# A change to a kernel

A Trainium2 kernel in raw Bass. Each change is traced through the code before it is run; then its result is given, and at the end why.

## The inputs

From the reference program:

~~~python
D_MODEL = 1024
BATCH = 1
SEQ = 1024
DEPTH = 1
GRID_W = 64
HEAD_DIM = 64
D_MIX = D_MODEL
A_HEADS = 8
A_KV_HEADS = 2
B_HEADS = 8
A_WIDTH = A_HEADS * HEAD_DIM
A_KV_WIDTH = A_KV_HEADS * HEAD_DIM
B_WIDTH = B_HEADS * HEAD_DIM
SPLITS = (A_WIDTH, A_KV_WIDTH, A_KV_WIDTH, A_WIDTH, B_WIDTH, B_WIDTH, B_WIDTH, B_WIDTH)
D_IN = sum(SPLITS)
Q_BLOCK = 128
AXIS_DIM = HEAD_DIM // 2
ROPE_PAIRS = AXIS_DIM // 2
ROPE_THETA = 10000.0
NA_KH = 8
NA_KW = 16
NA_COL_BLOCK = 16
NA_BAND = NA_COL_BLOCK + NA_KW
EPS = 1e-6
A_HEAD_DIM = 64
A_WIDTH_2 = A_HEADS * A_HEAD_DIM
DECAY_LORA = 64
ICLR_LORA = 64
DECAY_SCALE = 0.6065306597
GN_EPS = 64e-5
QK_NOPE_DIM = 64
QK_ROPE_DIM = 32
V_HEAD_DIM = 64
Q_LORA_RANK = 256
KV_LORA_RANK = 128
B_WIDTH_2 = B_HEADS * V_HEAD_DIM
NORM_EPS = 1e-6
N_BRANCHES = 2
SHIFT_COLS = 3 * A_WIDTH_2 + DECAY_LORA + ICLR_LORA
IN_COLS = SHIFT_COLS + A_WIDTH_2 + Q_LORA_RANK + KV_LORA_RANK + QK_ROPE_DIM + B_WIDTH_2 + N_BRANCHES * D_MODEL
def setup_inputs(seed=0):
    out = dict(first_inputs(seed))
    for name, value in second_inputs(seed + 1).items():
        if name != "x":
            out[name + "_2"] = value
    return out
def setup_inputs(seed=0):
    import zlib
    import numpy as np
    out = dict(_drawn_inputs(seed))
    spreads = {}
    factors = {'norm_gain': 8.0,
     'q_norm_a': 8.0,
     'k_norm_a': 8.0,
     'na_rpb': 8.0,
     'b_gate_2': 8.0,
     'k_k_2': 49.144,
     'gn_bias_2': 58.593,
     'g_q_2': 8.0,
     'g_kv_2': 7.947,
     'w0_2': 3.376,
     'w_decay_up_2': 6.012,
     'w_iclr_up_2': 2.888,
     'k_a_2': 8.0,
     'gn_gain_2': 8.0}
    for name, (base, spread) in spreads.items():
        noise = np.random.default_rng([zlib.crc32(name.encode()), seed]).standard_normal(out[name].shape)
        drawn = base * np.exp(spread * noise) if base else spread * noise
        out[name] = __import__('jax').numpy.asarray(drawn.astype(out[name].dtype))
    for name, factor in factors.items():
        out[name] = (out[name] * factor).astype(out[name].dtype)
    return out
~~~

## The kernel

This version passes the check below. Parts that the changes do not touch are left out, as marked.

~~~python
from contextlib import ExitStack
import numpy as np
import concourse.bass as bass
from concourse import mybir
F = mybir.dt.float32
R = mybir.dt.float32r
I32 = mybir.dt.int32
ALU = mybir.AluOpType
ACT = mybir.ActivationFunctionType
X = mybir.AxisListType.X
KB = 1024
T = 1024
D = 1024
NT = 8
NEG = -1.0e30
DECAY = 0.6065306597
C_ID, C_CAUS, C_BLK, C_BLKM = 0, 128, 256, 384
# ... lines 18 to 29 left out
def constants():
# ... lines 31 to 33 left out
    c[:, C_CAUS:C_CAUS + 128] = np.where(p[None, :] <= p[:, None], 0.0, NEG)
# ... lines 35 to 56 left out
    c[:, C_COS:C_COS + 512] = np.cos(ang).reshape(8, 128, 64).transpose(1, 0, 2).reshape(128, 512)
    c[:, C_SIN:C_SIN + 512] = (np.sin(ang) * sign).reshape(8, 128, 64).transpose(1, 0, 2).reshape(128, 512)
    c[:, C_RST:C_RST + 1024] = (np.arange(T) % 64 != 0)[None]
    return c.astype(np.float32)
class Event:
    tables_known = False
    def __init__(self, sem, engine=None, step=1):
        self.sem, self.engine, self.step, self.n, self.at = sem, engine, step, 0, {}
    def up(self, key):
        self.n += self.step
        self.mark(key)
        if self.engine is not None:
            self.engine.last = (self.sem, self.n)
        return self.step
    def mark(self, key):
        if Event.tables_known and self.at[key] != self.n:
            raise ValueError(key)
        self.at[key] = self.n
# ... lines 75 to 89 left out
class Waits:
    def __init__(self, engine):
        self.engine, self.seen = engine, {}
    def wait_ge(self, sem, value):
        if Event.tables_known and value and self.seen.get(id(sem), 0) < value:
            self.seen[id(sem)] = value
            self.engine.wait_ge(sem, value)
def bc(ap, dim, n):
    shape = list(ap.shape)
    shape.insert(dim, n)
    return ap.unsqueeze(dim).to_broadcast(shape)
def tile128(i):
    return slice(128 * i, 128 * i + 128)
def half512(half):
    return slice(512 * half, 512 * half + 512)
def build(nc, a, out):
    ctx = ExitStack()
    with ctx:
# ... lines 108 to 111 left out
        def landing(name):
            return event("d_" + name, None, 16)
        BASE = nc.sbuf_base + (-nc.sbuf_base) % 32
        count = [0]
        def sb(shape, dt, offset):
            count[0] += 1
            return nc.alloc_sbuf_tensor_at(f"t{count[0]}", shape, dt, offset=BASE + offset)
# ... lines 119 to 125 left out
        def psum(key):
            return banks[where.get(key, 0)]
        RA, RW, RC, RS, W0 = 0, 64 * KB, 104 * KB, 108 * KB, 114 * KB
        AH = sb([128, 8, T], R, RA)
        AL = sb([128, 8, T], R, RA + 32 * KB)
        WST = sb([128, 2048], F, RW)
        WHI = [sb([128, 2048], R, RW + (8 + 8 * i) * KB) for i in range(2)]
        WLO = [sb([128, 2048], R, RW + (24 + 8 * i) * KB) for i in range(2)]
        CST = sb([128, C_END], F, RC)
        VT = sb([128, 128], F, RS)
        VTR = sb([128, 128], F, RS + 512)
        STAT = sb([128, 512], F, RS + 1024)
        POSI = sb([8, 128], I32, RS + 3072)
        HALF = sb([128, 128], F, RS + 3584)
        NMX = sb([128, 16], F, RS + 4096)
        RSM = sb([128, 16], F, RS + 4160)
        RIN = sb([128, 16], F, RS + 4224)
        XS = [sb([128, D], F, W0 + (4 * i if i < 4 else 24 + 4 * i) * KB) for i in range(NT)]
        JUNK = sb([128, D], F, W0 + 56 * KB)
        GAIN1 = sb([128, D], F, W0 + 60 * KB)
        MIXA = sb([128, 8, 512], F, W0)
        QKV = sb([128, 8, 768], F, W0 + 16 * KB)
        QT = sb([128, 4, T], R, W0 + 40 * KB)
        KTS = [sb([128, 2, T], R, W0 + o * KB) for o in (56, 83)]
        PB = [sb([128, T], F, W0 + (64 + 4 * i) * KB) for i in range(2)]
        COS = sb([128, 8, 64], F, W0 + 64 * KB)
        SIN = sb([128, 8, 64], F, W0 + 66 * KB)
        GT = sb([128, 640], F, W0 + 68 * KB)
        TMP = sb([128, 512], F, W0 + 71 * KB)
        ROT = [sb([128, 2, 256], F, W0 + (73 + 2 * z) * KB) for z in range(2)]
        PTA = [[t_.rearrange("p (k c) -> p k c", c=256) for t_ in (hi_, lo_)]
# ... lines 157 to 162 stand in the diff
        QH, QL, KH, KL = (sb([128, T], R, W0 + (32 + 4 * i) * KB) for i in range(4))
        VBAND = sb([128, 16, 128], F, W0 + 48 * KB)
        GBP = sb([128, 8, 128], F, W0 + 56 * KB)
        BIAS = [sb([128, 2, 3, 384], F, W0 + (60 + 9 * i) * KB) for i in range(2)]
        PBN = [[sb([128, 384], F, W0 + 78 * KB + 1536 * (2 * i + s)) for s in range(2)] for i in range(3)]
        GSC = [sb([128, 128], F, W0 + 87 * KB + 512 * i) for i in range(2)]
        VGS = [sb([128, 256], F, W0 + (88 + i) * KB) for i in range(4)]
        GTT = [sb([128, 128], F, W0 + 92 * KB + 512 * i) for i in range(2)]
        TG = [sb([128, 128], F, RS + 4928 + 512 * i) for i in range(2)]
        XN = sb([128, 8, D], F, W0)
        XR = sb([128, 8, D], F, W0 + 32 * KB)
        FG = sb([128, D], F, W0 + 64 * KB)
        JK2 = sb([128, D], F, W0 + 68 * KB)
        GAIN2 = sb([128, D], F, W0 + 72 * KB)
        WHI.append(sb([128, 2048], R, W0 + 76 * KB))
        WLO.append(sb([128, 2048], R, W0 + 84 * KB))
        STG = [sb([128, T], F, W0 + 4 * i * KB) for i in range(3)]
        WA = sb([128, T], F, W0 + 12 * KB)
        LW = sb([128, 512], F, W0 + 16 * KB)
        RST = sb([128, 512], F, W0 + 18 * KB)
        KA1 = sb([128, 4], F, W0 + 20 * KB)
        S2 = sb([128, 2, 64], F, W0 + 20 * KB + 512)
        CD = DECAY
        TU, CU_, MP = 256, 4, 2
        NU = 16
        class Slot:
            def __init__(self, n):
                self.n, self.at = n, W0 + (21 + 37 * n) * KB
                self.FR, self.FK, self.FV = (self.buf([128, TU + 1]) for _ in range(3))
                self.AR, self.BK = self.buf([128, 2, CU_, 64]), self.buf([128, CU_, 2, 64])
                self.BON, self.YT, self.ZAT = (self.buf([128, TU]) for _ in range(3))
# ... lines 194 to 239 left out
        def cst(col, n):
            return CST[:, col:col + n]
        ident = cst(C_ID, 128)
        def mask(col, n):
            return bc(cst(col, 64), 1, n)
        def vec(name, k=0):
# ... lines 246 to 250 left out
        band_d = dram("band_bias", [8, 16, 3, 15, 32])
        bias_d = dram("tile_bias", [8, 2, 128, 1152])
# ... lines 253 to 264 left out
        for c in (512, 0, 256, 768, 1024):
            wplan.append(([w1[:, c:c + 256]], 8, 256))
        for h in range(4):
            for c in ((2304, 2816), (1280, 1792)):
                wplan.append(([w1[:, c_ + 128 * h:c_ + 128 * h + 128] for c_ in c], 8, 256))
        for c in range(0, 1024, 256):
            wplan.append(([wo1[:, c:c + 256]], 8, 256))
        TILES = [("f", 12), ("f", 0), ("f", 4), ("f", 8), ("z", 0), ("f", 1), ("f", 5), ("f", 9), ("f", 2), ("f", 6),
                 ("f", 10), ("z", 1), ("f", 3), ("f", 7), ("f", 11), ("z", 2), ("z", 3)] + [("b", n) for n in range(4)] + [("g", n) for n in range(16)]
        first_col = dict(f=0, z=1664, b=2592, g=3104)
        PAIRS = [TILES[n:n + 2] for n in range(0, len(TILES), 2)]
        wplan.append(([w2[:, 2176:2432]], 8, 256))
        wplan.append(([w2[:, 2432:2592]], 8, 160))
        for pair in PAIRS:
            cols = [first_col[kind] + 128 * n for kind, n in pair]
            wplan.append(([w2[:, c:c + 128] for c in cols], 8, 128 * len(pair)))
        UKV = len(wplan)
        wplan.append(([a["w_ukv_2"]], 1, 1024))
        wplan.append(([a["w_uq_2"]], 2, 768))
        MERGES = [(br, n + m) for n in (0, 2) for br in (1, 0) for m in range(2)]
        for br, n in MERGES:
            wplan.append(([a[("w_out_a_2", "w_out_b_2")[br]][:, 256 * n:256 * n + 256]], 4, 256))
        for c in range(0, 1024, 256):
            wplan.append(([a["w_o_2"][:, c:c + 256]], 8, 256))
        def wsize(b):
            return wplan[b][1] * wplan[b][2]
        def wlast(b):
            return (wsize(b) - 1) // 512
        OUT1 = 13
        def wslot(b):
            return 2 if b == OUT1 + 3 else (b + (b > OUT1 + 3)) % 2
        def wbefore(b):
# ... lines 297 to 304 stand in the diff
        d_vgs = [landing(f"vgs{n}") for n in range(4)]
        d_fg, d_rst, d_lw, d_kr, d_zt, d_gp = (landing(n) for n in ("fg", "rst", "lw", "kr", "zt", "gp"))
        d_cn = [landing(f"cn{n}") for n in range(2)]
        d_stage = [landing(f"stage{i}") for i in range(3)]
        d_f = [[landing(f"{m}{n}") for m in ("fr", "fk", "fv")] for n in range(2)]
        d_za = [landing(f"za{n}") for n in range(2)]
        d_y = [landing(f"y{n}") for n in range(2)]
        d_ga = [landing(f"ga{n}") for n in range(2)]
        d_ya = [landing(f"ya{n}") for n in range(4)]
        def by(engine, *those):
            return [event(n, engine) for n in those]
        dense_mm, tile_tr, vec_tr, head_tr, score_mm, prob_tr, value_mm, out_mm = by(
            PE, "dense_mm", "tile_tr", "vec_tr", "head_tr", "score_mm", "prob_tr", "value_mm", "out_mm")
        prep_mm, turn_tr, gram_mm, inv_mm, plan_mm, chain_mm, norm_mm, lat_tr = by(
            PE, "prep_mm", "turn_tr", "gram_mm", "inv_mm", "plan_mm", "chain_mm", "norm_mm", "lat_tr")
        w_hi, square, tile_hi, qkv_out, rope_sq, gate_a, split_hi, head_q, prob, prob_hi, value_hi, value_t = by(
            ACTE, "w_hi", "square", "tile_hi", "qkv_out", "rope_sq", "gate_a", "split_hi", "head_q", "prob", "prob_hi", "value_hi", "value_t")
        qk_hi, v_out, g_out, dense_out, prep_a, inv_a, plan_a, norm_a, lat_a, merge_a = by(
            ACTE, "qk_hi", "v_out", "g_out", "dense_out", "prep_a", "inv_a", "plan_a", "norm_a", "lat_a", "merge_a")
        w_lo_v, norm_v, tile_lo, rope_v, gain_v, split_lo, head_k, top, prob_lo, attn_v, pos_v, vec_v, value_lo = by(
            DVE, "w_lo_v", "norm_v", "tile_lo", "rope_v", "gain_v", "split_lo", "head_k", "top", "prob_lo", "attn_v", "pos_v", "vec_v", "value_lo")
        qk_lo, mixed_v, resid_v, prep_v, gram_v, inv_v, plan_v, chain_v, norm2_v, lat_v, merge_v = by(
            DVE, "qk_lo", "mixed_v", "resid_v", "prep_v", "gram_v", "inv_v", "plan_v", "chain_v", "norm2_v", "lat_v", "merge_v")
        half_p, w_lo, power_p, rope_p, zero_p, prep_p, lat_p, band_lo = by(
            POOL, "half_p", "w_lo", "power_p", "rope_p", "zero_p", "prep_p", "lat_p", "band_lo")
        EARLY = (0, 1, 2, 3, OUT1 - 1, OUT1, OUT1 + 1, UKV - 1, *range(UKV + 2 + len(MERGES), len(wplan) - 1))
        class Weights:
            def __init__(self, fetch=None, part=None, left=None):
                self.b, self.ready, self.coming, self.ticks = -1, 0, None, [0, 0]
                self.fetch, self.part, self.left = fetch, part, left
            def fetch_next(self):
                n = self.ready + (self.coming is not None)
                if n < len(wplan) and self.coming is None:
# ... lines 338 to 340 left out
            def split(self, rest):
                if self.coming is None:
# ... lines 343 to 363 left out
            def tick(self, products):
                self.ticks[0] += products
                while self.coming is not None and self.coming[0] <= self.b + (2 if self.b == OUT1 + 1 else 1) and self.ticks[0] >= 20 + 9 * self.ticks[1]:
# ... lines 367 to 418 left out
        class Interleave:
# ... lines 420 to 433 left out
            def units_all(self):
# ... lines 435 to 437 left out
                while flows:
                    steps = [next(f, None) for f in flows]
                    flows = [f for f, us in zip(flows, steps) if us is not None]
                    if len(flows) == 1:
                        next(self.late, None)
                    self.fill(sum(us for us in steps if us is not None) + (0.7 if len(flows) == 1 else 0))
# ... lines 444 to 494 left out
        def pe_program(e, w):
# ... lines 496 to 506 left out
            wt = Weights(left=lambda b: dense_mm.mark(("block", b)))
# ... lines 508 to 515 left out
            def product(dst, lefts, rights, key, ready=None):
                n = len(lefts)
                for k in range(n):
# ... lines 519 to 521 left out
                    e.matmul(dst, lh, rh, start=k == 0, stop=False)
                    e.matmul(dst, lh, rl, start=False, stop=False)
                    m = e.matmul(dst, ll, rh, start=False, stop=k == n - 1)
                m.then_inc(dense_mm.sem, dense_mm.up(key))
            def by_tokens(dst, i, hi, lo, kt, key, acts=(AH, AL), ready=None):
                product(dst, [(acts[0][:, k, tile128(i)], acts[1][:, k, tile128(i)]) for k in range(kt)],
                        [(hi[:, k, :], lo[:, k, :]) for k in range(kt)], key, ready)
            def by_columns(dst, c, half, hi, lo, kt, key, acts=(AH, AL), ready=None):
                product(dst, [(hi[:, k, tile128(c)], lo[:, k, tile128(c)]) for k in range(kt)],
                        [(acts[0][:, k, half512(half)], acts[1][:, k, half512(half)]) for k in range(kt)], key, ready)
            def turn_tile(phase, i, src):
                for g in range(2):
                    key = (phase, i, g)
                    ps = bank(key, ALL, (tile_hi, key), (tile_lo, key))
                    for k in range(4):
                        m = e.transpose(ps[:, tile128(k)], src[:, 512 * g + 128 * k:512 * g + 128 * k + 128], ident)
# ... lines 538 to 541 left out
            w.wait_ge(*d_cst["all"])
# ... lines 543 to 581 left out
            def paired(P, scores, values, pbuf, tbuf, otbuf, between=None):
# ... lines 583 to 600 left out
                def outputs(p):
# ... lines 602 to 604 left out
                    for s in range(2):
                        m = e.matmul(ob[:, 64 * s:64 * s + 64], otbuf[:, tile128(s)], cst(C_I64, 64), start=True, stop=True)
# ... lines 607 to 632 left out
            def between_a(n):
# ... lines 634 to 644 left out
                elif n == 7:
                    w.wait_ge(*d_vec["all"])
                    w.wait_ge(*pos_v["pos"])
                    ps = bank_at("vec", 7, (vec_v, "vec"))
                    m = e.transpose(ps[:, 0:128], VTR[:, :], ident)
                    m.then_inc(vec_tr.sem, vec_tr.up("vec"))
# ... lines 651 to 701 left out
            for p in range(4):
                hi, lo = enter()
                for x, (what, half) in enumerate(QK):
                    ps = bank_at(("band", what, p, half), (0, 1, 7, 2)[x], (qk_hi, (what, p, half)), (qk_lo, (what, p, half)))
# ... lines 706 to 750 left out
            def dense(il):
                for what, key, k in dense_walk(il, wt):
                    if what == "pause":
                        yield
                    elif what == "mm":
# ... lines 756 to 771 left out
                        if key[0] == "c":
                            i = 4 * key[2] + key[3]
                            dst = ps[:, 0:wplan[b][2]]
                            (lh, ll), (rh, rl) = (AH[:, k, tile128(i)], AL[:, k, tile128(i)]), (hi[:, k, :], lo[:, k, :])
                        else:
                            dst = ps
                            (lh, ll), (rh, rl) = ((hi[:, k, tile128(key[2])], lo[:, k, tile128(key[2])]),
                                                  (AH[:, k, half512(key[3])], AL[:, k, half512(key[3])]))
                        e.matmul(dst, lh, rh, start=k == 0, stop=False)
                        e.matmul(dst, lh, rl, start=False, stop=False)
                        m = e.matmul(dst, ll, rh, start=False, stop=k == 7)
# ... lines 783 to 785 left out
            def unit(il, u):
# ... lines 787 to 798 left out
                def head_sums(sq, ready, key):
                    ps = mine(key, (norm2_v, (u, key, "mean")))
                    w.wait_ge(*ready)
                    for m in range(MP):
                        i = e.matmul(ps[:, 2 * m:2 * m + 2], sq[:, tile128(m)], cst(C_ONE2, 2), start=True, stop=True)
# ... lines 804 to 814 left out
                for p0, name in ((0, "decay"), (64, "rate")):
                    ps = mine(name, (prep_a, (u, name)))
                    w.wait_ge(*d_lw["all"])
# ... lines 818 to 830 left out
                def turn(name, src, *ready):
# ... lines 832 to 834 left out
                    for m in range(MP):
                        s = AR[:, 0, 2 * m:2 * m + 2, :].rearrange("p c t -> p (c t)") if name == "a" else src[:, tile128(m)]
# ... lines 837 to 846 left out
                m = e.matmul(ps[:, 0:TU], cst(C_BLK, 128), TM[:, :], start=True, stop=True)
# ... lines 848 to 962 left out
                m = e.matmul(ps[:, 0:TU], cst(C_BLKM, 128), S.YT[:, :], start=True, stop=True)
# ... lines 964 to 1026 left out
            def latent_scores(n):
# ... lines 1028 to 1036 left out
                if h:
                    w.wait_ge(*d_kr["all"])
# ... lines 1039 to 1119 left out
        def act_program(e, w):
            def part(b, p):
                o = slice(512 * p, min(512 * p + 512, wsize(b)))
                w.wait_ge(*d_w[b])
                if wbefore(b) is not None:
# ... lines 1125 to 1138 left out
            def norm_square(phase, i, src, junk, c0):
                w.wait_ge(*ACTE.last or (None, 0))
                e.activation(junk, src, ACT.Square, accum_out=STAT[:, c0 + i:c0 + i + 1]).then_inc(square.sem, square.up((phase, i)))
# ... lines 1142 to 1175 left out
            def split_keys(kv, i):
# ... lines 1177 to 1179 left out
                e.activation(KS[:, 0:2, :].bitcast(R), bc(QKV[:, i, 512 + 64 * kv:576 + 64 * kv], 1, 2), ACT.Copy).then_inc(
# ... lines 1181 to 1296 left out
            for p in range(4):
                wt.enter()
                for x, (what, half) in enumerate(QK):
                    wt.tick(24)
                    w.wait_ge(*dense_mm[what, p, half])
                    if what == "q":
                        e.activation(banded(QH[:, half512(half)]), by_band(psum(("band", what, p, half))), ACT.Copy).then_inc(
                            qk_hi.sem, qk_hi.up((what, p, half)))
                    else:
                        e.activation(KH[:, half512(half)], psum(("band", what, p, half)), ACT.Copy, scale=0.125).then_inc(qk_hi.sem, qk_hi.up((what, p, half)))
# ... lines 1307 to 1361 left out
            def dense(il):
                for what, key, k in dense_walk(il, wt):
                    if what == "pause":
                        yield
                    elif what == "out":
                        if key == ("c", 1, 0, 2):
                            for t, dst in enumerate((SINT, COST)):
                                w.wait_ge(*lat_v["angle", t])
                                e.activation(dst[:, :, :], dst[:, :, :], ACT.Sin).then_inc(lat_a.sem, lat_a.up(("sin", t)))
# ... lines 1371 to 1382 left out
            def unit(il, u):
# ... lines 1384 to 1398 left out
                w.wait_ge(*vec_v["vec"])
                for name, dst, bias in (("decay", SG, "w0"), ("rate", AI, "a0")):
                    w.wait_ge(*prep_mm[u, name])
                    e.activation(dst[:, :], psum((u, name))[:, 0:TU], ACT.Sigmoid, bias=vec(bias, j)).then_inc(prep_a.sem, prep_a.up((u, name)))
# ... lines 1403 to 1437 left out
                def blocks_out(key, dst):
                    w.wait_ge(*inv_mm[u, key])
                    pv = psum((u, key))[:, 0:64 * CU_].rearrange("p (x c) -> p x c", x=CU_)
                    e.activation(dst, pv, ACT.Copy).then_inc(inv_a.sem, inv_a.up((u, key)))
# ... lines 1442 to 1457 left out
                w.wait_ge(*zero_p[n, "bf"])
# ... lines 1459 to 1465 left out
                for name, dst in (("mt", None), ("g", S.GS), ("q", None), ("y", S.YL)):
                    if dst is not None:
                        w.wait_ge(*plan_mm[u, name])
                        for q in range(2):
                            pv = psum((u, (name, q)))[:, 0:64 * MP].rearrange("p (m c) -> p m c", c=64)
                            o = dst[:, :, :].rearrange("p (m q) c -> p m q c", q=2)[:, :, q, :]
# ... lines 1472 to 1489 left out
            def late():
                for _ in range(LANDED):
                    yield
                for x in range(4):
                    w.wait_ge(*d_cn[x // 2]["all"])
# ... lines 1495 to 1499 left out
                for g in range(2):
                    for k in range(3):
                        w.wait_ge(*lat_tr["ct", k, g])
                        e.activation(CTH[:, k, half512(g)], psum(("ct", k, g)), ACT.Identity, scale=vec("g_q", k) if k < 2 else vec("g_kv")).then_inc(
# ... lines 1504 to 1549 left out
            for m in range(3):
                w.wait_ge(*d_stage[m]["all"])
# ... lines 1552 to 1595 left out
            w.wait_ge(*vec_v["vec"])
            for x, (br, n) in enumerate(MERGES):
                wt.enter()
                wt.ahead()
                for c in range(2):
# ... lines 1601 to 1603 left out
                    e.activation(GA[u % 2][:, :], GA[u % 2][:, :], ACT.Sigmoid, bias=vec("b_gate", 8 * br + ct)).then_inc(merge_a.sem, merge_a.up(("gate", u)))
# ... lines 1605 to 1627 left out
        def dve_program(e, w):
# ... lines 1629 to 1638 left out
            def normed(phase, i, src, dst, gain, c0, key):
                w.wait_ge(*power_p[phase, i])
                e.scalar_tensor_tensor(out=dst, in0=src, scalar=STAT[:, c0 + 16 + i:c0 + 17 + i], in1=gain, op0=ALU.mult, op1=ALU.mult).then_inc(
# ... lines 1642 to 1650 left out
            def first_norm(i):
                mean_square("x", i, 0)
                w.wait_ge(*d_gain["1"])
# ... lines 1654 to 1664 left out
            def rope(i, n):
# ... lines 1666 to 1671 left out
                e.tensor_tensor(q3, q3, bc(s3, 2, 64), ALU.mult).then_inc(rope_v.sem, rope_v.up(("scaled", i, n)))
# ... lines 1673 to 1676 left out
                s5 = bc(SIN[:, i, :], 1, heads).rearrange("p h (x f c) -> p h x f c", x=2, f=2)
                o5 = ROT[z][:, 1, 0:wd].rearrange("p (h x f c) -> p h x f c", x=2, f=2, c=16)
                w.wait_ge(*rope_v["gained", i, n])
                w.wait_ge(*d_sin["all"])
# ... lines 1681 to 1698 left out
            for n in range(3):
# ... lines 1700 to 1716 left out
                if n == 0:
                    w.wait_ge(*d_qg["all"])
                    e.tensor_scalar(GT[:, 0:64], GT[:, 0:64], 0.125, None, ALU.mult).then_inc(gain_v.sem, gain_v.up("q0"))
                    w.wait_ge(*gain_v["q0"])
                    e.tensor_copy(GT[:, 64:512].rearrange("p (h c) -> p h c", c=64), bc(GT[:, 0:64], 1, 7)).then_inc(gain_v.sem, gain_v.up("q"))
                    w.wait_ge(*d_kg["all"])
# ... lines 1723 to 1727 left out
            def split_keys(kv, i):
                w.wait_ge(*split_hi["k", kv, i])
                e.tensor_tensor(KS[:, 2:4, :], bc(QKV[:, i, 512 + 64 * kv:576 + 64 * kv], 1, 2), KS[:, 0:2, :], ALU.subtract).then_inc(
# ... lines 1731 to 1750 left out
            def maximum(src, z, key=None):
                e.tensor_reduce(NMX[:, z % 16:z % 16 + 1], src, X, ALU.max, negate=True).then_inc(top.sem, top.up(key or z))
            def paired(P, stat, tbuf, out_of, between=None):
                for n in range(-1, len(P) + 2):
# ... lines 1755 to 1764 left out
                    if n >= 3 and n % 2:
# ... lines 1766 to 1771 left out
                        for s in range(2):
                            o, gate = out_of(P.items[n - 3 + s])
                            ps = psum(("o", z))[:, 64 * s:64 * s + 64]
                            if gate is None:
# ... lines 1776 to 1790 left out
            def between_a(n):
                i, step = n // 4, n % 4
                if n == -1:
# ... lines 1794 to 1796 left out
                    w.wait_ge(*d_posi["all"])
                    w.wait_ge(*zero_p["vtr"])
                    w.wait_ge(*d_vec["all"])
# ... lines 1800 to 1816 left out
                if n == 7:
                    w.wait_ge(*vec_tr["vec"])
                    e.tensor_copy(VT[:, :], psum("vec")[:, 0:128]).then_inc(vec_v.sem, vec_v.up("vec"))
# ... lines 1820 to 1831 left out
            def band_row(m, s):
# ... lines 1833 to 1837 left out
                w.wait_ge(*d_bias[t // 4][p])
# ... lines 1839 to 1841 left out
            def band_gates(m):
# ... lines 1843 to 1845 left out
                w.wait_ge(*d_gb[m // 8 - 8])
# ... lines 1847 to 1849 left out
                e.tensor_tensor(GSC[m % 2].rearrange("p (s c) -> p s c", s=2), GBP[:, m % 8, :].rearrange("p (s c) -> p s c", s=2),
                                bc(RIN[:, c:c + 2], 2, 64), ALU.mult).then_inc(attn_v.sem, attn_v.up((m, "gates")))
# ... lines 1852 to 1869 left out
            for p in range(4):
                wt.enter()
                for x, (what, half) in enumerate(QK):
# ... lines 1873 to 1877 left out
                    ps = psum(("band", what, p, half))
# ... lines 1879 to 1925 left out
            for i in range(NT):
# ... lines 1927 to 1930 left out
                w.wait_ge(*d_fg["all"])
                normed("n1", i, XR[:, i, :], XR[:, i, :], FG[:, :], 24, ("final", i))
                if i:
                    w.wait_ge(*d_gain["2"])
# ... lines 1935 to 1953 left out
            w.wait_ge(*vec_v["vec"])
            for q in EVERY:
                w.wait_ge(*q["norms"])
            e.tensor_tensor(ang, bc(VT[:, 0:8], 2, 16), bc(cst(C_INV, 16), 1, 8), ALU.mult).then_inc(*latent("ang"))
            for t, (dst, turn_, add) in enumerate(((SINT[:, :, :], 0.0, 0.0), (COST[:, :, :], 0.25, float(np.pi / 2)))):
# ... lines 1959 to 1965 left out
                e.scalar_tensor_tensor(out=f2(dst), in0=f2(yy), scalar=-c1, in1=f2(ang), op0=ALU.mult, op1=ALU.add).then_inc(*latent(("c1", t)))
                w.wait_ge(*lat_v["c1", t])
                e.scalar_tensor_tensor(out=f2(dst), in0=f2(yy), scalar=-c2, in1=f2(dst), op0=ALU.mult, op1=ALU.add).then_inc(*latent(("c2", t)))
                w.wait_ge(*lat_v["c2", t])
                e.scalar_tensor_tensor(out=f2(dst), in0=f2(yy), scalar=-c3, in1=f2(dst), op0=ALU.mult, op1=ALU.add).then_inc(*latent(("c3", t)))
                w.wait_ge(*lat_v["c3", t])
                e.tensor_scalar(dst, dst, add, None, ALU.add).then_inc(*latent(("added", t)))
                w.wait_ge(*lat_v["added", t])
                e.tensor_scalar(dst, dst, 3.1415925, -3.1415925, ALU.min, ALU.max).then_inc(*latent(("angle", t)))
            RA_, RB_ = RT[:, 0], RT[:, 1]
            def rotate(x4, cos, sin, key):
                w.wait_ge(*DVE.last)
                e.tensor_tensor(RA_, x4, bc(cos, 2, 2), ALU.mult).then_inc(*latent((key, "cos")))
                e.tensor_tensor(RB_[:, :, 0, :], x4[:, :, 1, :], sin, ALU.mult).then_inc(*latent((key, "sin0")))
                e.tensor_tensor(RB_[:, :, 1, :], x4[:, :, 0, :], sin, ALU.mult).then_inc(*latent((key, "sin1")))
# ... lines 1981 to 1987 left out
            w.wait_ge(*vec_v["vec"])
# ... lines 1989 to 1998 left out
            def unit(il, u):
# ... lines 2000 to 2011 left out
                def loaded(m):
                    w.wait_ge(*d_f[n][m][u])
                    if h == 0:
                        w.wait_ge(*zero_p[u, "previous"])
                def head_mean(key, c0, mul, add, floor):
                    w.wait_ge(*prep_mm[u, key])
                    if floor is None:
# ... lines 2019 to 2034 left out
                shifted(S.FK, TM, vec("mu", 4 + j), (u, "k1"))
                w.wait_ge(*prep_v[u, "k1"])
                e.tensor_scalar(KK[:, :], k_, vec("k_k", j), None, ALU.mult).then_inc(*did("kk"))
                yield STAGE_US
                w.wait_ge(*prep_a[u, "decay"])
                w.wait_ge(*d_rst["all"])
                e.tensor_tensor_scan(CU[:, :], RST[:, 0:TU], SG[:, :], 0.0, ALU.mult, ALU.add).then_inc(*did("cu"))
                loaded(0)
                shifted(S.FR, TM, vec("mu", j), (u, "r1"))
# ... lines 2044 to 2048 left out
                shifted(S.FV, TM, vec("mu", 8 + j), (u, "v1"))
# ... lines 2050 to 2063 left out
                e.tensor_scalar(TM[:, :], AI[:, :], vec("k_a", j), KA1[:, j:j + 1], ALU.mult, ALU.add).then_inc(*did("ks"))
# ... lines 2065 to 2075 left out
                e.scalar_tensor_tensor(out=TM[:, :], in0=r_, scalar=vec("r_k", j), in1=k_, op0=ALU.mult, op1=ALU.mult).then_inc(*did("bo"))
                e.tensor_tensor(ch3(CU[:, :]), BK[:, :, 0, :], bc(PCT[:, :], 2, 64), ALU.mult).then_inc(*did("bh"))
                e.tensor_tensor(ch3(SG[:, :]), BK[:, :, 1, :], bc(PCT[:, :], 2, 64), ALU.mult).then_inc(*did("kh"))
# ... lines 2079 to 2123 left out
                w.wait_ge(*zero_p[n, "bd"])
# ... lines 2125 to 2182 left out
                e.tensor_scalar(YT[:, :], YT[:, :], vec("gn_gain", j), vec("gn_bias", j), ALU.mult, ALU.add).then_inc(*normal("gained"))
# ... lines 2184 to 2190 left out
            def late():
# ... lines 2192 to 2207 left out
                w.wait_ge(*lat_a["sin", 1])
# ... lines 2209 to 2216 left out
                for g in range(2):
                    for k in range(3):
                        w.wait_ge(*lat_a["ct", k, g])
                        e.scalar_tensor_tensor(out=CTL[:, k, half512(g)], in0=psum(("ct", k, g)), scalar=vec("g_q", k) if k < 2 else vec("g_kv"),
# ... lines 2221 to 2224 left out
            for h in range(4):
                S = slots[h % 2]
                w.wait_ge(*d_f[h % 2][0]["wa", h])
                if h == 0:
                    w.wait_ge(*zero_p["wa", "previous"])
                if h:
                    w.wait_ge(*prep_v["wa shift", h - 1])
                shifted(S.FR, S.SH[7], vec("mu", 12), ("wa shift", h))
# ... lines 2233 to 2257 left out
            for i in range(NT):
                pe4 = QN[i % 2][:, :].rearrange("p (h c) -> p h c", c=96)[:, :, 64:96].rearrange("p h (f c) -> p h f c", f=2)
                w.wait_ge(*lat_a["qn", i, 1])
                rotate(pe4, bc(COST[:, i, :], 1, 8), bc(SINT[:, i, :], 1, 8), ("rot", i))
# ... lines 2262 to 2267 left out
            for m in range(3):
                w.wait_ge(*d_stage[m]["all"])
# ... lines 2270 to 2281 left out
            for n in range(64 + 3):
# ... lines 2283 to 2290 left out
                if n < 64:
# ... lines 2292 to 2295 left out
                    e.tensor_tensor(ps[:, wd - 128:wd], ps[:, wd - 128:wd], cst(C_CAUS, 128), ALU.add).then_inc(attn_v.sem, attn_v.up((z, "masked")))
                    w.wait_ge(*attn_v[z, "masked"])
# ... lines 2298 to 2350 left out
            for n in range(4):
                wt.enter()
                for i in range(NT):
                    if n == 3:
                        mean_square("out", i, 24)
                        w.wait_ge(*d_gp["all"])
# ... lines 2357 to 2361 left out
        def pool_program(e, w):
            e.dma_start(CST[:, :], a["consts"][:, 0:C_END]).then_inc(d_cst.sem, d_cst.up("all"))
            e.memset(HALF[:, :], -0.5).then_inc(half_p.sem, half_p.up("all"))
            def part(b, p):
# ... lines 2366 to 2369 left out
                if wbefore(b) is not None:
# ... lines 2371 to 2374 left out
                e.tensor_tensor(WLO[wslot(b)][:, o], WST[:, o], WHI[wslot(b)][:, o].bitcast(F), ALU.subtract).then_inc(w_lo.sem, w_lo.up((b, p)))
            wt = Weights(part=part)
            def power(dst, src, n, key):
                w.wait_ge(*half_p["all"])
                e.tensor_tensor(dst, src, HALF[:, 0:n], ALU.pow).then_inc(power_p.sem, power_p.up(key))
            def norm_power(phase, i, c0):
                w.wait_ge(*norm_v["ms", phase, i])
                power(STAT[:, c0 + 16 + i:c0 + 17 + i], STAT[:, c0 + 8 + i:c0 + 9 + i], 1, (phase, i))
            def rope(i, n):
                c0, heads = HEADS[n]
                w.wait_ge(*rope_v["gained", i, n])
                w.wait_ge(*d_cos["all"])
                for key in rope_before(i, n):
                    w.wait_ge(*rope_v[key])
                e.tensor_tensor(ROT[i % 2][:, 0, 0:64 * heads].rearrange("p (h c) -> p h c", c=64),
                                QKV[:, i, c0:c0 + 64 * heads].rearrange("p (h c) -> p h c", c=64), bc(COS[:, i, :], 1, heads), ALU.mult).then_inc(
                    rope_p.sem, rope_p.up((i, n)))
            norm_power("x", 0, 0)
            for n in range(3):
                wt.enter()
                for i in range(NT):
                    if n == 0:
                        for m in (1, 2) if i == 0 else (i + 2,):
                            if m < NT:
                                norm_power("x", m, 0)
                    wt.tick(12)
                    if n:
                        rope(i, n - 1)
                heads = HEADS[n][1]
                o = 64 + 32 * n
                w.wait_ge(*rope_v["mean", n])
                power(STAT[:, o + 192:o + 192 + 8 * heads], STAT[:, o + 96:o + 96 + 8 * heads], 8 * heads, ("rope", n))
# ... lines 2407 to 2412 stand in the diff
                    wt.tick(12)
                    if n == 0 and i >= 6:
                        rope(i - 6, 2)
                    elif n and i < 6:
                        rope(i + 2, 2)
                wt.leave()
            POOL.end("attention a")
            for q in EVERY:
                w.wait_ge(*q["attention a"])
            def eight_tiles():
                wt.enter()
                for _ in range(8):
                    wt.tick(12)
                wt.leave()
            eight_tiles()
            for p in range(4):
                wt.enter()
                for _ in QK:
                    wt.tick(24)
                wt.leave()
                if p < 3:
                    eight_tiles()
            for p, r in MIXED:
                w.wait_ge(*tile_hi["b", p, r])
                w.wait_ge(*attn_v[B_Z + 8 * p + 4 * r + 3, "out"])
                e.tensor_tensor(by_band(AL[:, 4 + p, half512(r)]), banded(MIXT[:, p, half512(r)]), by_band(AH[:, 4 + p, half512(r)]).bitcast(F), ALU.subtract).then_inc(
                    band_lo.sem, band_lo.up((p, r)))
            wt.enter()
            for _ in range(2):
                wt.tick(12)
            POOL.end("attention b")
# ... lines 2444 to 2465 left out
            def first_columns(n, u):
                if u % 4 == 0:
# ... lines 2468 to 2470 left out
                    e.memset(slots[n].FV[:, 0:1], 0.0).then_inc(zero_p.sem, zero_p.up((u, "previous")))
            def unit(il, u):
# ... lines 2473 to 2480 left out
                def spread(key, c0, spread_before):
# ... lines 2482 to 2486 left out
                    e.tensor_copy(S.HX[:, :, :], bc(STAT[:, c0 + 8:c0 + 8 + CU_], 2, 64)).then_inc(prep_p.sem, prep_p.up((u, key, "spread")))
# ... lines 2488 to 2507 left out
                e.tensor_tensor(S.DG[:, :, :], mask(C_I64, CU_), bc(S.PCT[:, :], 2, 64), ALU.mult).then_inc(*did("dg"))
# ... lines 2509 to 2556 left out
            for n, S in enumerate(slots):
                e.memset(S.BD[:, :, :], 0.0).then_inc(zero_p.sem, zero_p.up((n, "bd")))
                e.memset(S.BF[:, :, :], 0.0).then_inc(zero_p.sem, zero_p.up((n, "bf")))
            for h in range(4):
                if h == 0:
                    e.memset(slots[0].FR[:, 0:1], 0.0).then_inc(zero_p.sem, zero_p.up(("wa", "previous")))
# ... lines 2563 to 2602 left out
        def sp_program(e, w):
            def fetch(b):
                src, kt, width = wplan[b]
# ... lines 2606 to 2610 left out
                if b == UKV:
                    by_head = src[0].rearrange("p (h s c) -> p s h c", s=2, c=64)
                    for s in range(2):
                        e.dma_start(WST[:, 512 * s:512 * s + 512].rearrange("p (h c) -> p h c", c=64), by_head[:, s]).then_inc(d_w.sem, d_w.up(b if s else (b, s)))
                else:
                    each = width // len(src)
                    for m, x in enumerate(src):
                        e.dma_start(st[:, :, each * m:each * m + each], x.rearrange("(k p) c -> p k c", p=128)).then_inc(
                            d_w.sem, d_w.up(b if m == len(src) - 1 else (b, m)))
            wt = Weights(fetch=fetch)
            def tile_load(dst, src, i, key):
                e.dma_start(dst, src).then_inc(d_x[i].sem, d_x[i].up(key))
            tile_load(XS[0][:, :], xv[0], 0, "in")
            e.dma_start(GAIN1[:, :], a["norm_gain"][0].partition_broadcast(128)).then_inc(d_gain.sem, d_gain.up("1"))
            wt.fetch_next()
            for i in range(1, NT):
                tile_load(XS[i][:, :], xv[i], i, "in")
            e.dma_start(COS[:, :, :], a["consts"][:, C_COS:C_COS + 512].rearrange("p (i c) -> p i c", c=64)).then_inc(d_cos.sem, d_cos.up("all"))
            e.dma_start(SIN[:, :, :], a["consts"][:, C_SIN:C_SIN + 512].rearrange("p (i c) -> p i c", c=64)).then_inc(d_sin.sem, d_sin.up("all"))
            e.dma_start(GT[:, 0:64], a["q_norm_a"][0].partition_broadcast(128)).then_inc(d_qg.sem, d_qg.up("all"))
            e.dma_start(GT[:, 512:576], a["k_norm_a"][0].partition_broadcast(128)).then_inc(d_kg.sem, d_kg.up("all"))
            for n in range(3):
                wt.enter()
                for _ in range(NT):
                    wt.tick(12)
                wt.leave()
                if n == 0:
                    srcs = {m: a[m + "_2" if m != "mu" else "mu_shift_2"].rearrange("(r c) -> r c", c=128) for m, _ in VROWS[1:] if m != "r_k"}
                    srcs["r_k"] = a["r_k_2"].rearrange("(r h) d -> r (h d)", h=2)
                    w.wait_ge(*zero_p["vtr"])
                    for m, rows in VROWS[1:]:
                        e.dma_start(VTR[VOFF[m]:VOFF[m] + rows, :], srcs[m]).then_inc(d_vec.sem, d_vec.up(m))
                    d_vec.mark("all")
                    e.dma_start(POSI[:, :], a["positions_2"].rearrange("a (r c) -> (a r) c", c=128)).then_inc(d_posi.sem, d_posi.up("all"))
            for n in range(2):
                wt.enter()
# ... lines 2647 to 2677 stand in the diff
                if p:
                    w.wait_ge(*attn_v[B_Z + 8 * p - 5 + 4 * r, 1, "biased"])
                e.dma_start(BIAS[r].rearrange("q s k x -> q s (k x)"), bias_d[2 * p:2 * p + 2, r].rearrange("s q x -> q s x")).then_inc(
                    d_bias[r].sem, d_bias[r].up(p))
            def store_values_and_gates(p, i):
                z = 8 * p + i
                w.wait_ge(*v_out[p, i])
                w.wait_ge(*mixed_v["gate", z])
                e.dma_start(vg_d[p, tile128(i), :], VGS[z % 4][:, :]).then_inc(d_vgs[z % 4].sem, d_vgs[z % 4].up(z))
            def load_values_and_gates(p):
                for z in range(8 * p + 4, 8 * p + 8):
                    w.wait_ge(*d_vgs[z % 4][z])
                rows = vg_d[p].rearrange("(r c) x -> r c x", c=64)
                if p:
                    w.wait_ge(*attn_v[B_Z + 8 * p - 1, "gates"])
                for t in range(NT):
                    e.dma_start(GBP[:, t, :], rows[8 * (t // 4):8 * (t // 4) + 8, 16 * (t % 4):16 * (t % 4) + 16, 128:256]).then_inc(d_gb.sem, d_gb.up((p, t)))
                d_gb.mark(p)
                if p:
                    w.wait_ge(*value_mm[B_Z + 8 * p - 1])
                for b in range(4):
# ... lines 2699 to 2705 stand in the diff
            for i in range(NT):
                wt.tick(12)
                store_values_and_gates(0, i)
            wt.leave()
            for p in range(4):
                wt.enter()
                load_values_and_gates(p)
                for _ in QK:
                    wt.tick(24)
                wt.leave()
                if p < 3:
                    wt.enter()
                    for n in range(8):
                        wt.tick(12)
                        store_values_and_gates(p + 1, n)
                        if n == 4:
                            load_biases(p + 1, 0)
                    wt.leave()
                    load_biases(p + 1, 1)
            wt.enter()
            for _ in range(2):
                wt.tick(12)
            for q in EVERY:
                w.wait_ge(*q["attention b"])
            for i in range(NT):
                tile_load(XR[:, i, :], xv[i], i, "residual")
            e.dma_start(FG[:, :], a["final_norm_gain"].partition_broadcast(128)).then_inc(d_fg.sem, d_fg.up("all"))
            e.dma_start(GAIN2[:, :], a["g_pre_2"].partition_broadcast(128)).then_inc(d_gain.sem, d_gain.up("2"))
            for n in range(2):
                if n:
                    wt.enter()
# ... lines 2737 to 2808 left out
            def late():
# ... lines 2810 to 2814 left out
                for g in range(2):
                    e.dma_start(CN[:, 4 * g:4 * g + 4, :], cn_d[512 * g:512 * g + 512].rearrange("(i p) c -> p i c", p=128)).then_inc(
                        d_cn[g].sem, d_cn[g].up("all"))
# ... lines 2818 to 2824 left out
            e.dma_start(RST[:, :], a["consts"][:, C_RST:C_RST + 512]).then_inc(d_rst.sem, d_rst.up("all"))
            e.dma_start(LW[0:64, :], a["w_decay_up_2"]).then_inc(d_lw.sem, d_lw.up("w"))
            e.dma_start(LW[64:128, :], a["w_iclr_up_2"]).then_inc(d_lw.sem, d_lw.up("all"))
# ... lines 2828 to 2838 left out
            for m in range(3):
                d_stage[m].mark("all")
# ... lines 2841 to 2845 left out
            e.dma_start(KTM[64:96, 1:8, :], bc(KTM[64:96, 0, :], 1, 7)).then_inc(d_kr.sem, d_kr.up("all"))
# ... lines 2847 to 2881 left out
            e.dma_start(GP[:, :], a["g_post_2"].partition_broadcast(128)).then_inc(d_gp.sem, d_gp.up("all"))
# ... lines 2883 to 2938 left out
~~~

## The check

Each version is built for the chip and then run in the instruction-level simulator with its race detector on. The run must end, and the outputs must be finite and agree with the reference within bounds. A version can fail by a data race, a semaphore race, a deadlock, NaN or inf, wrong values, a read of memory that it has not written, or a refusal by the build. The simulator fills memory that was never written with NaN and refuses most reads of bytes that still belong to an earlier tile.

## Change 1, to the kernel above

~~~diff
--- before.py
+++ after.py
@@ -157,6 +157,7 @@
                for hi_, lo_ in ((sb([128, 2048], R, W0 + 72 * KB), sb([128, 2048], R, RW)), (WHI[0], WLO[0]))]
         VHL = sb([128, 8, 768], R, W0 + 16 * KB)[:, :, 0:256].rearrange("p k (v s c) -> p k v s c", s=2, v=2)
         OTA = sb([128, 256], F, W0 + 91 * KB)
+        UNSEEN = sb([128, 384], F, W0 + 92 * KB)
         QS = sb([128, 4, 2, 64], F, W0 + 80 * KB)
         KS = sb([128, 4, 64], F, W0 + 82 * KB)
         MIXT = sb([128, 4, T], F, W0 + 16 * KB)
@@ -297,8 +298,9 @@
             return next((x for x in range(b - 1, -1, -1) if wslot(x) == wslot(b)), None)
         def wview(pair, b):
             return pair[wslot(b)][:, 0:wsize(b)].rearrange("p (k c) -> p k c", k=wplan[b][1])
-        d_cst, d_gain, d_w, d_cos, d_sin, d_qg, d_kg, d_vec, d_posi, d_band, d_gb = (landing(n) for n in (
-            "cst", "gain", "w", "cos", "sin", "qg", "kg", "vec", "posi", "band", "gb"))
+        d_cst, d_gain, d_w, d_cos, d_sin, d_qg, d_kg, d_vec, d_posi, d_rpb, d_gb = (landing(n) for n in (
+            "cst", "gain", "w", "cos", "sin", "qg", "kg", "vec", "posi", "rpb", "gb"))
+        d_band = [landing(f"band{n}") for n in range(2)]
         d_vb = [landing(f"vb{b}") for b in range(4)]
         d_x = [landing(f"x{i}") for i in range(NT)]
         d_bias = [landing(f"bias{r}") for r in range(2)]
@@ -2407,6 +2409,7 @@
                 wt.leave()
                 if n == 0:
                     e.memset(VTR[:, :], 0.0).then_inc(zero_p.sem, zero_p.up("vtr"))
+                    e.memset(UNSEEN[:, :], NEG).then_inc(zero_p.sem, zero_p.up("unseen"))
             for n in range(2):
                 wt.enter()
                 for i in range(NT):
@@ -2647,31 +2650,33 @@
                 for _ in range(NT):
                     wt.tick(12)
                 wt.leave()
-            masked = lambda runs, n: bass.AP(a["consts"].tensor, C_CAUS + 1, [[0, runs], [1, n]])
-            e.dma_start(band_d.rearrange("h q k d c -> (h q k d) c"), masked(8 * 16 * 3 * 15, 32)).then_inc(d_band.sem, d_band.up("masked"))
-            e.dma_start(bias_d[0].rearrange("r q (x c) -> (r q x) c", c=96), masked(2 * 128 * 12, 96)).then_inc(d_bias[0].sem, d_bias[0].up("masked"))
-            w.wait_ge(*d_bias[0]["masked"])
-            e.dma_start(bias_d[1:8].rearrange("h r q x -> h (r q x)"), bass.AP(bias_d.tensor, 0, [[0, 7], [1, 2 * 128 * 1152]])).then_inc(
-                d_bias[1].sem, d_bias[1].up("masked"))
-            w.wait_ge(*d_band["masked"])
+            def band_table(n, dst, src):
+                if n > 1:
+                    w.wait_ge(*d_band[n % 2][n - 2])
+                e.dma_start(dst, src).then_inc(d_band[n % 2].sem, d_band[n % 2].up(n))
+            w.wait_ge(*zero_p["unseen"])
+            for n in range(6):
+                band_table(n, band_d.rearrange("h q k d c -> (h q k) (d c)")[tile128(n // 2), 240 * (n % 2):240 * (n % 2) + 240], UNSEEN[:, 0:240])
+            for n in range(16):
+                band_table(6 + n, bias_d[n // 2, n % 2].rearrange("q (k x) -> q k x", k=3), bc(UNSEEN[:, :], 1, 3))
+            for n in (20, 21):
+                w.wait_ge(*d_band[n % 2][n])
             rpb = a["na_rpb"].tensor
             for h in range(8):
                 for to, q0, nq in ((0, 8, 8), (480, 0, 16), (968, 0, 8)):
                     e.dma_start(bass.AP(band_d.tensor, 16 * 1440 * h + 1440 * q0 + to, [[1441, nq], [32, 15], [1, 16]]),
-                                bass.AP(rpb, 465 * h + 7, [[0, nq], [31, 15], [1, 16]])).then_inc(d_band.sem, d_band.up((h, to)))
+                                bass.AP(rpb, 465 * h + 7, [[0, nq], [31, 15], [1, 16]])).then_inc(d_rpb.sem, d_rpb.up((h, to)))
             for q in range(16):
                 e.dma_start(bass.AP(band_d.tensor, 1440 * q + (0 if q < 8 else 976), [[16 * 1440, 8], [32, 15], [1, 16]]),
-                            bass.AP(rpb, 15 - q, [[465, 8], [31, 15], [1, 16]])).then_inc(d_band.sem, d_band.up(("edge", q)))
-            d_band.mark("table")
-            w.wait_ge(*d_band["table"])
-            w.wait_ge(*d_bias[1]["masked"])
+                            bass.AP(rpb, 15 - q, [[465, 8], [31, 15], [1, 16]])).then_inc(d_rpb.sem, d_rpb.up(("edge", q)))
+            d_rpb.mark("all")
+            w.wait_ge(*d_rpb["all"])
             for r in range(2):
                 for q in range(8):
                     o, d = (32 * min(q, 4), 7 - max(q, 4)) if r else (32 * max(q - 4, 0), 7 - min(q, 4))
                     for k in range(3):
-                        e.dma_start(bass.AP(bias_d.tensor, 128 * 1152 * r + 16 * 1152 * q + 384 * k + o, [[2 * 128 * 1152, 8], [1152, 16], [1, 256]]),
-                                    bass.AP(band_d.tensor, 480 * k + 32 * d, [[16 * 1440, 8], [1440, 16], [1, 256]])).then_inc(d_band.sem, d_band.up((r, q, k)))
-            d_band.mark("all")
+                        band_table(22 + 24 * r + 3 * q + k, bass.AP(bias_d.tensor, 128 * 1152 * r + 16 * 1152 * q + 384 * k + o, [[2 * 128 * 1152, 8], [1152, 16], [1, 256]]),
+                                   bass.AP(band_d.tensor, 480 * k + 32 * d, [[16 * 1440, 8], [1440, 16], [1, 256]]))
             for q in EVERY:
                 w.wait_ge(*q["attention a"])
             def load_biases(p, r):
@@ -2699,7 +2704,8 @@
                     for k in range(4):
                         e.dma_start(VBAND[:, 4 * b + k, :], rows[4 * k:4 * k + 4, BAND[b]:BAND[b] + 32, 0:128]).then_inc(d_vb[b].sem, d_vb[b].up((p, k)))
                     d_vb[b].mark(p)
-            w.wait_ge(*d_band["all"])
+            for n in (68, 69):
+                w.wait_ge(*d_band[n % 2][n])
             wt.enter()
             for r in range(2):
                 load_biases(0, r)
~~~

### Trace

1. The diff in order.
- Adds `UNSEEN`, [128,384] F at W0+92 KB.
- Replaces the single landing semaphore `d_band` by `d_rpb` plus a list `d_band[0..1]`.
- Pool gains a memset of `UNSEEN` to NEG after the `vtr` memset, counted on `zero_p`.
- SP's three masked DRAM fills become 6 stores into `band_d` and 16 into `bias_d`, from `UNSEEN`. The 40 `na_rpb` copies count on `d_rpb`, and the 48 `band_d` to `bias_d` copies go through `band_table`.
- The wait before `load_biases(0, r)` becomes waits on n = 68 and 69.

2. Space. `UNSEEN` is 384*4 = 1536 bytes, ending at offset 114*1024 + 92*1024 + 1536 = 212480. The usable space that the Trainium skill gives under "SBUF — State Buffer" is about 208 KiB, 212992 bytes after the descriptor scratch. 512 bytes remain, less whatever `BASE` adds if it does not itself stand for that scratch. `GTT` already ends at 93 KB. Slot 1 starts at 21+37 = 58 KB with a stride of 37 KB, so its tail may lie near 95 KB; its length is in left-out lines. The printed lines give no overflow.

3. Neighbours of bytes 92 to 93.5 KB while `UNSEEN` lives. Attention a: `KTS[1]` 83 to 91, `OTA` 91 to 92, `QS` 80 to 82, `KS` 82 to 83. First norm: `XS` up to 56, `JUNK` 56 to 60, `GAIN1` 60 to 64. Also `VGS` 88 to 92 and the third `WLO` 84 to 92. None touches 92 KB. Among the printed buffers the overlap is with `GTT` (92 to 93) in attention b and perhaps slot 1 later.

4. Can `GTT` be written while a store still reads `UNSEEN`? The last readers are n = 20 and 21, and SP executes `for n in (20, 21): w.wait_ge(*d_band[n % 2][n])` before the first `na_rpb` copy. `GSC` is computed in `band_gates` after `w.wait_ge(*d_gb[m // 8 - 8])`. The `d_gb` loads are issued by SP later in its program, after n = 68 and 69. `GTT`, with the same [128,128] pair shape, belongs to that gate chain by name; its writing line is left out. Through `d_gb` the order is firm; slot buffers come still later, after the "attention b" ends. Nothing printed writes these bytes earlier.

5. First write of `UNSEEN`. Pool runs `e.memset(UNSEEN[:, :], NEG)` with `zero_p.up("unseen")` right after `vtr`, before the wt loop of n = 1. SP waits `zero_p["unseen"]` before n = 0. F memset into SBUF on Pool is legal, as with `HALF`. The earlier `zero_p["vtr"]` wait keeps its lower value, and both increments come from Pool in sequence. SP reaches the wait after its five weight blocks, and Pool's memset depends on nothing SP issues after that wait: no cycle.

6. Shapes of the `band_d` stores. [8,16,3,15,32] as (h q k)(d c) is [384,480]. n = 0 takes rows 0:128, columns 0:240; n = 3 rows 128:256, columns 240:480; n = 5 rows 256:384, columns 240:480. Together 384*480 = 184320 elements, all of 8*16*1440. Source `UNSEEN[:, 0:240]` is [128,240]. Every element is filled.

7. Shapes of the `bias_d` stores. n = 0 gives `bias_d[0, 0]`, n = 7 `bias_d[3, 1]`, n = 15 `bias_d[7, 1]`: all 16 blocks. Each [128,1152] becomes [128,3,384]; `bc(UNSEEN[:, :], 1, 3)` is [128,3,384] with step 0 in the middle. The repeated element is on the source, which "DMA: Bandwidth & Descriptors" allows; partitions stay in dim 0. The `KTM` copy uses the same source form. No destination element is named twice.

8. Values. The old source started at `C_CAUS + 1` of row 0, where column > row gives NEG for the next 127 columns. 32 and 96 elements stay inside that run, so the old fill was NEG. The new one is NEG as well.

9. Semaphores of `band_table`. n = 0 raises `d_band[0]` to 16, n = 1 `d_band[1]` to 16. n = 2 first waits for `d_band[0]` >= 16, then raises it to 32. n = 21 waits `d_band[1]` >= 160 and raises it to 176; n = 20 brings `d_band[0]` to 176. n = 22 waits for 176, already met. n = 68 and 69 end both at 560. Could a later DMA's partial increments meet an earlier wait? Only one DMA per semaphore is in flight, so no value is met by a mixture.

10. Order of masked stores against `na_rpb` copies. Completion of 20 implies all even n, since each was waited for before its successor's issue; 21 likewise for odd n. So both tables are NEG before any overwrite. The 40 copies bring `d_rpb` to 640, and only the full total is awaited through `mark("all")`. Their destinations and sources are unchanged.

11. Final copies. Index 22 + 24*r + 3*q + k: first 22, middle (r=1,q=0,k=0) 46, last 22+24+21+2 = 69; 48 distinct keys. They start after `d_rpb["all"]`, so the `band_d` reads are ordered. The largest run is 32*7 + 256 = 480, inside a k block. Destinations differ by r, 16-row q block or k, so copies in pairs do not collide.

12. Removed waits. `d_bias[0]["masked"]`, `d_band["masked"]`, `d_bias[1]["masked"]` guarded the DRAM fills; 20 and 21 now cover both tables. `d_bias[r]` starts at zero, p = 0 raises it to 16, and `w.wait_ge(*d_bias[t // 4][p])` takes its value from the same table. `load_biases(0, r)` follows 68 and 69, hence all 48 copies.

13. Names and counts. All printed uses of `d_band` are indexed by parity. Two semaphores are added to roughly 130 listed ones.

14. Weighing. No step gives a failure. The riskiest access is the store read of `UNSEEN` beside the later `GTT` write, closed by the waits on 20 and 21 ahead of the `d_gb` loads. The remaining doubt is the space margin and left-out lines near 92 KB. The forecast is that the kernel passes.

Verdict before the run: it passes the check (chance of passing: 88 in 100).

### Result

The version passed the check. It also gave the right result on a Trainium2 chip.

## Why change 1 passed

A near version failed with a semaphore race:

~~~text
SemaphoreRace: SP (I-303) waits for semaphore $109 d_band >= 16, which can be met by SP (I-300) (incremented it to 16) and also by SP (I-301) (incremented it to 32): on hardware the wait may pass after either.
~~~

From that version to this one (the hunks that bear on the fault; one other is left out):

~~~diff
--- before.py
+++ after.py
@@ -299,6 +299,7 @@
         def wview(pair, b):
             return pair[wslot(b)][:, 0:wsize(b)].rearrange("p (k c) -> p k c", k=wplan[b][1])
-        d_cst, d_gain, d_w, d_cos, d_sin, d_qg, d_kg, d_vec, d_posi, d_band, d_gb = (landing(n) for n in (
-            "cst", "gain", "w", "cos", "sin", "qg", "kg", "vec", "posi", "band", "gb"))
+        d_cst, d_gain, d_w, d_cos, d_sin, d_qg, d_kg, d_vec, d_posi, d_rpb, d_gb = (landing(n) for n in (
+            "cst", "gain", "w", "cos", "sin", "qg", "kg", "vec", "posi", "rpb", "gb"))
+        d_band = [landing(f"band{n}") for n in range(2)]
         d_vb = [landing(f"vb{b}") for b in range(4)]
         d_x = [landing(f"x{i}") for i in range(NT)]
@@ -2650,35 +2651,31 @@
                     wt.tick(12)
                 wt.leave()
-            def band_table(key, dst, src, behind=None):
-                if behind is not None:
-                    w.wait_ge(*d_band[behind])
-                e.dma_start(dst, src).then_inc(d_band.sem, d_band.up(key))
+            def band_table(n, dst, src):
+                if n > 1:
+                    w.wait_ge(*d_band[n % 2][n - 2])
+                e.dma_start(dst, src).then_inc(d_band[n % 2].sem, d_band[n % 2].up(n))
             w.wait_ge(*zero_p["unseen"])
             for n in range(6):
-                band_table(("unseen", n), band_d.rearrange("h q k d c -> (h q k) (d c)")[tile128(n // 2), 240 * (n % 2):240 * (n % 2) + 240], UNSEEN[:, 0:240],
-                           ("unseen", n - 2) if n > 1 else None)
-            for h in range(8):
-                for r in range(2):
-                    n = 6 + 2 * h + r
-                    band_table(("unseen", n), bias_d[h, r].rearrange("q (k x) -> q k x", k=3), bc(UNSEEN[:, :], 1, 3), ("unseen", n - 1))
-            w.wait_ge(*d_band["unseen", 21])
+                band_table(n, band_d.rearrange("h q k d c -> (h q k) (d c)")[tile128(n // 2), 240 * (n % 2):240 * (n % 2) + 240], UNSEEN[:, 0:240])
+            for n in range(16):
+                band_table(6 + n, bias_d[n // 2, n % 2].rearrange("q (k x) -> q k x", k=3), bc(UNSEEN[:, :], 1, 3))
+            for n in (20, 21):
+                w.wait_ge(*d_band[n % 2][n])
             rpb = a["na_rpb"].tensor
             for h in range(8):
                 for to, q0, nq in ((0, 8, 8), (480, 0, 16), (968, 0, 8)):
                     e.dma_start(bass.AP(band_d.tensor, 16 * 1440 * h + 1440 * q0 + to, [[1441, nq], [32, 15], [1, 16]]),
-                                bass.AP(rpb, 465 * h + 7, [[0, nq], [31, 15], [1, 16]])).then_inc(d_band.sem, d_band.up((h, to)))
+                                bass.AP(rpb, 465 * h + 7, [[0, nq], [31, 15], [1, 16]])).then_inc(d_rpb.sem, d_rpb.up((h, to)))
             for q in range(16):
                 e.dma_start(bass.AP(band_d.tensor, 1440 * q + (0 if q < 8 else 976), [[16 * 1440, 8], [32, 15], [1, 16]]),
-                            bass.AP(rpb, 15 - q, [[465, 8], [31, 15], [1, 16]])).then_inc(d_band.sem, d_band.up(("edge", q)))
-            d_band.mark("table")
-            w.wait_ge(*d_band["table"])
+                            bass.AP(rpb, 15 - q, [[465, 8], [31, 15], [1, 16]])).then_inc(d_rpb.sem, d_rpb.up(("edge", q)))
+            d_rpb.mark("all")
+            w.wait_ge(*d_rpb["all"])
             for r in range(2):
                 for q in range(8):
                     o, d = (32 * min(q, 4), 7 - max(q, 4)) if r else (32 * max(q - 4, 0), 7 - min(q, 4))
                     for k in range(3):
-                        band_table(("seen", 24 * r + 3 * q + k), bass.AP(bias_d.tensor, 128 * 1152 * r + 16 * 1152 * q + 384 * k + o, [[2 * 128 * 1152, 8], [1152, 16], [1, 256]]),
-                                   bass.AP(band_d.tensor, 480 * k + 32 * d, [[16 * 1440, 8], [1440, 16], [1, 256]]),
-                                   ("seen", 24 * r + 3 * q + k - 2) if 24 * r + 3 * q + k > 1 else None)
-            d_band.mark("all")
+                        band_table(22 + 24 * r + 3 * q + k, bass.AP(bias_d.tensor, 128 * 1152 * r + 16 * 1152 * q + 384 * k + o, [[2 * 128 * 1152, 8], [1152, 16], [1, 256]]),
+                                   bass.AP(band_d.tensor, 480 * k + 32 * d, [[16 * 1440, 8], [1440, 16], [1, 256]]))
             for q in EVERY:
                 w.wait_ge(*q["attention a"])
~~~

The place most likely to break is the overlap of two table DMAs that SP keeps in flight. SP issues n = 0 and n = 1 with nothing between them, and before n = 2 it must know that n = 0 has landed. The deciding line is `w.wait_ge(*d_band[n % 2][n - 2])`, over `d_band = [landing(f"band{n}") for n in range(2)]`. n = 0 takes `d_band[0]` to 16 and n = 1 takes `d_band[1]` to 16. n = 2 adds to `d_band[0]` only after its 16 has been awaited. Each semaphore therefore has at most one DMA outstanding, and each awaited value has one cause.

The near version put all of these on one `d_band`. Its six `band_d` stores and its 48 last copies waited for the key two back, and its 16 `bias_d` stores for the key one back. Its message says that the wait for 16 can be met by I-300 (to 16) or by I-301 (to 32). These are n = 0 and n = 1, the first two DMAs to count on that `d_band`, and the wait for 16 is the one for `("unseen", 0)`.

The rule comes from the message and from the Trainium skill's "DMA: Bandwidth & Descriptors". Up to 16 engines finish independently, so a second DMA in flight can fill the first one's count; one semaphore is needed per in-flight slot where a wait counts only some of the DMAs in flight. The 40 `na_rpb` copies may share `d_rpb`, because SP awaits only their full total of 640.

The trace in hindsight. The forecast was right. Step 9 decided it: at most one DMA is outstanding per semaphore, 176 on both at n = 20 and 21, and 560 on both at the end. Step 10 rightly adds that only the full `d_rpb` total is awaited.

Step 4 rested on a guess: the line that writes `GTT` is left out, and its place behind the `d_gb` loads was inferred from the name. Step 2 left the value of `BASE` open, and slot 1's length was not printed. The pass settles that the build accepts `UNSEEN` there and that the race detector found no conflict on its bytes. The chip run gave the right result as well.

To carry over. When a change bounds a stream of DMAs by waiting for the one two back, check that DMAs in flight together count on different semaphores, or that only the total of all issued so far is awaited.
